# A change to a kernel

A Trainium2 kernel in Tile for eight cores. Each change is traced through the code before it is run; then its result is given, and at the end why.

## The inputs

From the reference program:

~~~python
D_MODEL = 1024
BATCH = 1
SEQ = 1024
DEPTH = 1
NSA_HEADS = 8
NSA_KV_GROUPS = 2
NSA_HEAD_DIM = 64
NSA_REP = NSA_HEADS // NSA_KV_GROUPS
N_BRANCH = 3
CMP_BLOCK = 32
CMP_STRIDE = 16
CMP_HIDDEN = 256
SLC_BLOCK = 64
SLC_TOPK = 16
WINDOW = 512
Q_BLOCK = 128
RET_HEADS = 4
RET_HEAD_DIM = 128
RET_CHUNK = 128
ROPE_BASE = 10000.0
NSA_WIDTH = NSA_HEADS * NSA_HEAD_DIM
NSA_KV_WIDTH = NSA_KV_GROUPS * NSA_HEAD_DIM
RET_WIDTH = RET_HEADS * RET_HEAD_DIM
MIX_WIDTH = NSA_WIDTH + RET_WIDTH
SPLIT_SIZES = (NSA_WIDTH, 2 * N_BRANCH * NSA_KV_WIDTH, NSA_HEADS * N_BRANCH, 3 * RET_WIDTH, RET_WIDTH)
IN_WIDTH = NSA_WIDTH + 2 * N_BRANCH * NSA_KV_WIDTH + NSA_HEADS * N_BRANCH + 3 * RET_WIDTH + RET_WIDTH
D_FF = 2816
PLE_DIM = 256
N_LN = 4
ALPHA = (2.0 * DEPTH) ** 0.25
BETA = (8.0 * DEPTH) ** -0.25
LN_EPS = 1e-5
NEG = -1e30
kernel_name = "hybrid_nsa_retention_macaron_deepnorm"
_drawn_inputs = setup_float32
def setup_float32(seed: int = 0) -> dict:
    key = jax.random.key(0)
    ks = jax.random.split(key, 16)
    f32 = jnp.float32
    nrm = lambda k, shape, s: jax.random.normal(k, shape, f32) * s
    return {
        "x": nrm(ks[0], (BATCH, SEQ, D_MODEL), 1.0),
        "p": nrm(ks[1], (DEPTH, BATCH, SEQ, PLE_DIM), 1.0),
        "ffn_w13": nrm(ks[2], (DEPTH, 2, D_MODEL, 2 * D_FF), D_MODEL ** -0.5),
        "ffn_w2": nrm(ks[3], (DEPTH, 2, D_FF, D_MODEL), BETA * D_FF ** -0.5),
        "w_in": nrm(ks[4], (DEPTH, D_MODEL, IN_WIDTH), D_MODEL ** -0.5),
        "cmp_pos": nrm(ks[5], (DEPTH, 2, CMP_BLOCK, NSA_HEAD_DIM), 0.1),
        "cmp_w1": nrm(ks[6], (DEPTH, 2, CMP_BLOCK * NSA_HEAD_DIM, CMP_HIDDEN), (CMP_BLOCK * NSA_HEAD_DIM) ** -0.5),
        "cmp_w2": nrm(ks[7], (DEPTH, 2, CMP_HIDDEN, NSA_HEAD_DIM), CMP_HIDDEN ** -0.5),
        "ret_gn_g": 1.0 + nrm(ks[8], (DEPTH, RET_WIDTH), 0.02),
        "ret_gn_b": nrm(ks[9], (DEPTH, RET_WIDTH), 0.02),
        "w_out": nrm(ks[10], (DEPTH, MIX_WIDTH, D_MODEL), BETA * MIX_WIDTH ** -0.5),
        "w_ple": nrm(ks[11], (DEPTH, PLE_DIM, D_MODEL), BETA * PLE_DIM ** -0.5),
        "w_ple_gate": nrm(ks[12], (DEPTH, D_MODEL, D_MODEL), D_MODEL ** -0.5),
        "ln_g": 1.0 + nrm(ks[13], (DEPTH, N_LN, D_MODEL), 0.02),
        "ln_b": nrm(ks[14], (DEPTH, N_LN, D_MODEL), 0.02),
    }
def setup_float32(seed=0):
    import zlib
    import numpy as np
    out = dict(_drawn_inputs(seed))
    spreads = {}
    factors = {'cmp_pos': 6.196, 'ret_gn_g': 8.0, 'ret_gn_b': 8.0}
    for name, (base, spread) in spreads.items():
        noise = np.random.default_rng([zlib.crc32(name.encode()), seed]).standard_normal(out[name].shape)
        drawn = base * np.exp(spread * noise) if base else spread * noise
        out[name] = __import__('jax').numpy.asarray(drawn.astype(out[name].dtype))
    for name, factor in factors.items():
        out[name] = (out[name] * factor).astype(out[name].dtype)
    return out
def setup_inputs():
    return {k: jnp.asarray(v).astype(jnp.bfloat16) for k, v in setup_float32(0).items()}
~~~

## The kernel

This version passes the check below. Parts that the changes do not touch are left out, as marked.

~~~python
import ml_dtypes
# ... lines 2 to 7 stand in the diff
ALU = mybir.AluOpType
AX = mybir.AxisListType
ALL = ("core_a", "core_b", "hbm")
NEG = -1e30
ALPHA = 2.0 ** 0.25
EPS = 1e-5
DFF = 2816
C_KT, C_RAW, C_V, C_ST, C_END = 0, 256, 512, 772, 1284
def input_shard_spec():
    return {"x": (None, ALL, None), "p": (None, None, ALL, None)}
def _tables():
    f = np.float32
    i = np.arange(128, dtype=np.float64)
    gamma = 1.0 - np.exp2(-5.0 - np.arange(4, dtype=np.float64))
    freqs = (10000.0 ** (-np.arange(0, 128, 2, dtype=np.float32) / 128)).astype(f)
    tab = np.zeros((8, 128, 276), f)
    cm = np.zeros((8, 128, 4, 63), f)
    pad = np.zeros((8, 1, 2, 4, 128), f)
    for n in range(8):
        pos = (128 * n + np.arange(128)).astype(f)
        ang = pos[:, None] * freqs[None, :]
        sc = 128.0 ** -0.5
        tab[n, :, 0:64] = np.cos(ang)
        tab[n, :, 64:128] = np.sin(ang)
        tab[n, :, 128:192] = np.cos(ang) * sc
        tab[n, :, 192:256] = np.sin(ang) * sc
        gch = gamma ** 128
        tab[n, :, 256:260] = gamma[None, :] ** (127 - i[:, None]) * gch[None, :] ** (-n)
        tab[n, :, 260:264] = gamma[None, :] ** (i[:, None] + 1) * gch[None, :] ** (n - 1)
        tab[n, 65:73, 264] = np.where(np.arange(8) >= n, NEG, 0.0)
        tab[n, :, 265:273] = (np.arange(8) < n).astype(f)[None, :]
        last = np.arange(63) * 16 + 31
        cm[n] = np.where(last[None, :] <= pos[:, None], 0.0, NEG)[:, None, :]
        for b in range(4):
            if n - 4 + b < 0:
                pad[n, :, :, b, :] = 1.0
    dec = np.where(i[None, :, None] - i[:, None, None] >= 0, 1.0, 0.0)
    dec = np.stack([np.where(i[None, :] >= i[:, None], g ** (i[None, :] - i[:, None]), 0.0) for g in gamma], 1)
# ... lines 46 to 52 stand in the diff
    b = ml_dtypes.bfloat16
    return (tab, dec.astype(f).reshape(128, 512), stat.astype(b), cm.reshape(8, 128, 252).astype(b),
            ind.reshape(8, 2048).astype(b), pad.reshape(8, 1, 1024).astype(b))
def kernel(tc, ins, outs):
    nc = tc.nc
    groups = [list(range(8))]
    tab_np, dec_np, stat_np, cm_np, ind_np, pad_np = _tables()
    d_tab = nc.inline_tensor(tab_np, name="c_tab")
    d_dec = nc.inline_tensor(dec_np, name="c_dec")
    d_stat = nc.inline_tensor(stat_np, name="c_stat")
    d_cm = nc.inline_tensor(cm_np, name="c_cm")
    d_ind = nc.inline_tensor(ind_np, name="c_ind")
    d_pad = nc.inline_tensor(pad_np, name="c_pad")
    x, p, out = ins["x"], ins["p"], outs[0]
    V, S, G, T = nc.vector, nc.scalar, nc.gpsimd, nc.tensor
    with tc.sbuf_pool(name="const", bufs=1) as cp, tc.sbuf_pool(name="wts", bufs=8) as wp, \
            tc.sbuf_pool(name="act", bufs=1) as ap, tc.sbuf_pool(name="rot", bufs=2) as rp:
        pid = nc.sync.partition_id()
# ... lines 71 to 83 stand in the diff
            nc.sync.dma_start(out=v, in_=src)
# ... lines 85 to 102 stand in the diff
                T.transpose(pt[:, k, :], src[:, k * 128:(k + 1) * 128], ident)
            h = (n + 1) // 2
# ... lines 105 to 152 stand in the diff
        lnb = cp.tile([128, 4096], BF, name="lnb")
        gng = cp.tile([128, 512], BF, name="gng")
        gnb = cp.tile([128, 512], BF, name="gnb")
        tab = cp.tile([128, 276], F32, name="tab")
        dec = cp.tile([128, 512], F32, name="dec")
        cm4 = cp.tile([128, 252], BF, name="cm4")
        w2c = cp.tile([128, 2, 2, 64], BF, name="w2c")
        posr = cp.tile([32, 128], BF, name="posr")
        posT = cp.tile([128, 32], BF, name="posT")
        pbias = cp.tile([128, 4], F32, name="pbias")
        G.dma_start(out=tab[:], in_=d_tab[bass.ds(gpid, 1), :, :].rearrange("o p c -> (o p) c"))
        G.dma_start(out=cm4[:], in_=d_cm[bass.ds(gpid, 1), :, :].rearrange("o p c -> (o p) c"))
        G.dma_start(out=dec[:], in_=d_dec[:, :])
# ... lines 166 to 171 stand in the diff
        G.dma_start(out=gnb[:], in_=ins["ret_gn_b"][0].partition_broadcast(128))
        mine = ap.tile([128, C_END], BF, name="mine")
        recv = ap.tile([128, 12, C_END], BF, name="recv")
        G.memset(recv[:, 0:4, :], 0.0)
        kslc = ap.tile([128, 2, 1024], BF, name="kslc")
        kwin = ap.tile([128, 2, 512], BF, name="kwin")
        vwin = ap.tile([128, 4, 130], BF, name="vwin")
        kown = ap.tile([128, 4, 128], BF, name="kown")
        kcmp = ap.tile([128, 2, 63], BF, name="kcmp")
        vcmp = ap.tile([63, 2, 65], BF, name="vcmp")
        qs = ap.tile([128, 8, 128], BF, name="qs")
# ... lines 183 to 196 stand in the diff
            class PA:
                def tile(self, shape, dt, name, tag):
                    return psA.tile(shape, dt, name=name, tag=tag, bufs={"mm": 4, "y": 1, "tp": 2}[tag])
# ... lines 200 to 210 stand in the diff
                pp = ps.tile([128, 512], F32, name="pp", tag="mm")
                for k in range(8):
                    T.matmul(pp[:, 0:n], lhsT=x1T[:, k, :], rhs=w[:, k, :], start=(k == 0), stop=(k == 7))
                return pp
            pkv = proj(512, 512)
            kvn = ap.tile([128, 512], BF, name="kvn")
            S.copy(kvn[:], pkv[:])
            pt = ps.tile([128, 8, 128], BF, name="tpp", tag="tp")
            for a in range(4):
                src = kvn[:, a * 64:(a + 1) * 64].unsqueeze(1).to_broadcast([128, 2, 64])
                dup = rp.tile([128, 2, 64], BF, name="dup")
                V.tensor_copy(dup[:], src)
                T.transpose(pt[:, a, :], dup[:].rearrange("p a b -> p (a b)"), ident)
            raw = mine[:, C_RAW:C_V].rearrange("p (a j) -> p a j", a=4)
            pe = pt[:, 0:4, :].rearrange("p a (j s) -> p a j s", s=2)
            V.tensor_copy(raw[0:64], pe[0:64, :, :, 0])
            S.copy(raw[64:128], pe[64:128, :, :, 1])
            vv = mine[:, C_V:C_ST].rearrange("p (b g d) -> p b g d", b=2, g=2)
# ... lines 229 to 231 left out
            S.copy(kwn[:], pwin[:, 0:128])
            V.tensor_copy(vv[:, 1, :, 0:64], pwin[:, 128:256].rearrange("p (g d) -> p g d", g=2))
            gate = ap.tile([128, 24], F32, name="gate")
            S.activation(gate[:], pwin[:, 256:280], ACT.Tanh, scale=0.5)
            V.tensor_scalar(gate[:], gate[:], 0.5, 0.5, ALU.mult, ALU.add)
            pt = ps.tile([128, 8, 128], BF, name="tpp", tag="tp")
            for g in range(2):
                T.transpose(pt[0:64, g, :], kvn[:, 256 + g * 64:320 + g * 64], ident)
                T.transpose(pt[64:128, 2 + g, :], kwn[:, g * 64:g * 64 + 64], ident)
            V.tensor_copy(mine[0:64, 0:256].rearrange("p (a b) -> p a b", a=2), pt[0:64, 0:2, :])
            V.tensor_copy(mine[64:128, 0:256].rearrange("p (a b) -> p a b", a=2), pt[64:128, 2:4, :])
            S.copy(kown[0:64, 0:2, :], pt[0:64, 0:2, :])
            S.copy(kown[0:64, 2:4, :], pt[64:128, 2:4, :])
            def rotate(pp, co, dst):
                xs = pp[:].rearrange("p (h t d) -> p h t d", h=4, t=2)
                cos = tab[:, co:co + 64].unsqueeze(1).to_broadcast([128, 4, 64])
                sin = tab[:, co + 64:co + 128].unsqueeze(1).to_broadcast([128, 4, 64])
                t1 = rp.tile([128, 4, 2, 64], F32, name="rt1")
                t2 = rp.tile([128, 4, 2, 64], F32, name="rt2")
# ... lines 251 to 257 left out
            def scale_heads(dst, src, c):
                V.tensor_tensor(dst[:].rearrange("p (h d) -> p h d", h=4), src[:].rearrange("p (h d) -> p h d", h=4),
                                tab[:, c:c + 4].unsqueeze(2).to_broadcast([128, 4, 128]), ALU.mult)
# ... lines 261 to 265 left out
            S.copy(vr[:], proj(2328, 512)[:])
            pst = ps.tile([128, 512], F32, name="pst", tag="mm")
            for h in range(4):
                sl = slice(h * 128, (h + 1) * 128)
                T.matmul(pst[:, sl], lhsT=kz[:, sl], rhs=vr[:, sl], start=(h == 0), stop=True, skip_group_check=True)
            S.copy(mine[:, C_ST:C_END], pst[:])
            with tc.collective(replica_groups=groups, shared_outs=[recv[:]], sems=1) as cc:
                (rs,) = cc.sems
                inc = cc.remote_dma_broadcast_einops(recv[:, 4:12, :], mine[:], remote_sem=rs, repeat="R p f -> S p R f")
                cc.wait_inc(rs, inc, acquire=[recv[:]])
            pq = proj(0, 512)
            qn = ap.tile([128, 512], BF, name="qn")
            S.mul(qn[:], pq[:], 0.125)
            pt = ps.tile([128, 8, 128], BF, name="tpp", tag="tp")
            for h in range(8):
                T.transpose(pt[0:64, h, :], qn[:, h * 64:(h + 1) * 64], ident)
            V.tensor_copy(qs[0:64], pt[0:64])
            V.tensor_copy(qw[0:64], qs[0:64])
            G.tensor_copy(qc[0:64], qs[0:64])
            qr = ap.tile([128, 512], BF, name="qr")
            rotate(proj(1304, 512), 0, qr)
            qx = ap.tile([128, 512], BF, name="qx")
            scale_heads(qx, qr, 260)
            qrT = ap.tile([128, 4, 128], BF, name="qrT")
            krT = ap.tile([128, 4, 128], BF, name="krT")
            qxT = ap.tile([128, 4, 128], BF, name="qxT")
            transpose_to(ps, qr, 4, qrT)
            transpose_to(ps, kr, 4, krT)
            transpose_to(ps, qx, 4, qxT)
            pg = proj(2840, 512)
            th = ap.tile([128, 512], F32, name="th")
            S.activation(th[:], pg[:], ACT.Tanh, scale=0.5)
            sg = ap.tile([128, 512], F32, name="sg")
            V.scalar_tensor_tensor(sg[:], th[:], 1.0, pg[:], ALU.add, ALU.mult)
            w1c = [wload(ins["cmp_w1"][0, kv].rearrange("(c p) n -> p c n", p=128)) for kv in range(2)]
            pt = ps.tile([128, 8, 128], BF, name="tpp", tag="tp")
            T.transpose(pt[:, 0, 0:32], posr[:], ident[0:32, 0:32])
            V.tensor_copy(posT[:], pt[:, 0, 0:32])
            pb = ps.tile([128, 512], F32, name="pb", tag="mm")
            for kv in range(2):
                for hf in range(2):
                    for c in range(16):
                        T.matmul(pb[:, kv * 2 + hf:kv * 2 + hf + 1], lhsT=w1c[kv][:, c, hf * 128:(hf + 1) * 128],
                                 rhs=posT[:, kv * 16 + c:kv * 16 + c + 1], start=(kv + hf + c == 0), stop=(c == 15),
# ... lines 310 to 335 stand in the diff
                    for c in range(16):
                        rhs = x2[:, kv * 2:kv * 2 + 2, c:c + 8 * 62 + 1:8]
                        T.matmul(ph[:, o:o + 126], lhsT=w1c[kv][:, c, hf * 128:(hf + 1) * 128], rhs=rhs,
# ... lines 339 to 519 stand in the diff
~~~

## The check

Each version is built for the chip and then run in the instruction-level simulator with its race detector on. The run must end, and the outputs must be finite and agree with the reference within bounds. A version can fail by a data race, a semaphore race, a deadlock, NaN or inf, wrong values, a read of memory that it has not written, or a refusal by the build. The simulator fills memory that was never written with NaN and refuses most reads of bytes that still belong to an earlier tile. Tile gives a tile its slot at its first write; tiles of one tag take their slots in the order in which the code first writes them, while other ready work may be reordered; a deadlock over slots is found when the kernel is built.

## Change 1, to the kernel above

~~~diff
--- before.py
+++ after.py
@@ -2,6 +2,7 @@
 import numpy as np
 import concourse.bass as bass
 from concourse import mybir
+from concourse.libnrt import PhysicalAddress, get_dma_mask_from_physical, logical_to_physical_core_id
 BF = mybir.dt.bfloat16
 F32 = mybir.dt.float32
 ACT = mybir.ActivationFunctionType
@@ -46,7 +47,11 @@
     eye4 = np.tile(np.eye(128, dtype=f), (1, 4))
     tri = np.where(np.arange(128)[None, :] > np.arange(128)[:, None], NEG, 0.0).astype(f)
     tri2 = np.where(np.arange(128)[None, :] > np.arange(128)[:, None], 0.0, NEG).astype(f)
-    stat = np.concatenate([eye4, np.tile(tri, (1, 4)), tri2], 1)
+    res = []
+    for c in (ALPHA, 2 * ALPHA):
+        hi = np.float32(np.float32(c).astype(ml_dtypes.bfloat16))
+        res += [np.eye(128, dtype=f) * hi, np.eye(128, dtype=f) * (f(c) - hi)]
+    stat = np.concatenate([eye4, np.tile(tri, (1, 4)), tri2] + res, 1)
     ind = np.zeros((8, 2, 8, 128), f)
     for r in range(8):
         ind[r, :, r, :] = 1.0
@@ -71,13 +76,14 @@
         gpid = nc.gpsimd.partition_id()
         xt = ap.tile([128, 1024], BF, name="x0")
         nc.sync.dma_start(out=xt[:], in_=x[0, :, :])
-        stat = cp.tile([128, 1152], BF, name="stat")
+        stat = cp.tile([128, 1664], BF, name="stat")
         nc.sync.dma_start(out=stat[:], in_=d_stat[:, :])
         ident = stat[:, 0:128]
         eye4 = stat[:, 0:512]
         tri4 = stat[:, 512:1024]
         tri = stat[:, 512:640]
         tri2 = stat[:, 1024:1152]
+        cres = [[stat[:, 1152 + 256 * i + 128 * j:1280 + 256 * i + 128 * j] for j in range(2)] for i in range(2)]
         def wload(src):
             t = wp.tile([128, 4096], BF, name="w")
             v = t[:, 0:src.shape[1] * src.shape[2]].rearrange("p (k c) -> p k c", k=src.shape[1])
@@ -85,18 +91,6 @@
             return v
         def kxn(w):
             return w.rearrange("(k p) c -> p k c", p=128)
-        def w13_loads(f):
-            w = kxn(ins["ffn_w13"][0, f])
-            res = []
-            for c in range(0, DFF, 512):
-                n = min(512, DFF - c)
-                res.append((n, wload(w[:, :, c:c + n]), wload(w[:, :, DFF + c:DFF + c + n])))
-                if c == 512 * 1:
-                    pass
-            return res
-        def w2_loads(f):
-            w = kxn(ins["ffn_w2"][0, f])
-            return [wload(w[:, k:min(k + 4, 22), :]) for k in range(0, 22, 4)]
         def transpose_to(psp, src, n, dst, tag="tp"):
             pt = psp.tile([128, 8, 128], BF, name="tpp", tag=tag)
             for k in range(n):
@@ -105,48 +99,69 @@
             V.tensor_copy(dst[:, 0:h, :], pt[:, 0:h, :])
             if n > h:
                 S.copy(dst[:, h:n, :], pt[:, h:n, :])
-        def ffn_mm(psp, xT, f):
+        def residual(y, xres, ci):
+            for j in range(2):
+                sl = slice(j * 512, (j + 1) * 512)
+                for i in range(2):
+                    T.matmul(y[:, sl], lhsT=cres[ci][i], rhs=xres[:, sl], start=(i == 0), stop=False)
+        def ffn_mm(psp, xT, xres, f):
             y = psp.tile([128, 1024], F32, name="y", tag="y")
             hT = ap.tile([128, 22, 128], BF, name="hT")
-            wa = w13_loads(f)
-            w2 = w2_loads(f)
-            k0 = 0
-            for n, a_w, u_w in wa:
+            w13 = kxn(ins["ffn_w13"][0, f])
+            w2 = kxn(ins["ffn_w2"][0, f])
+            chunks = []
+            for c in range(0, DFF, 512):
+                n = min(512, DFF - c)
+                chunks.append((c // 128, n, wload(w13[:, :, c:c + n]), wload(w13[:, :, DFF + c:DFF + c + n]),
+                               wload(w2[:, c // 128:(c + n) // 128, :])))
+            for k0, n, a_w, u_w, w2t in chunks:
                 pa = psp.tile([128, 512], F32, name="pa", tag="mm")
                 pu = psp.tile([128, 512], F32, name="pu", tag="mm")
                 for k in range(8):
                     T.matmul(pa[:, 0:n], lhsT=xT[:, k, :], rhs=a_w[:, k, :], start=(k == 0), stop=(k == 7))
                 for k in range(8):
                     T.matmul(pu[:, 0:n], lhsT=xT[:, k, :], rhs=u_w[:, k, :], start=(k == 0), stop=(k == 7))
+                if k0 == 0:
+                    residual(y, xres, 1)
                 sa = rp.tile([128, 512], BF, name="sa")
                 S.activation(sa[:, 0:n], pa[:, 0:n], ACT.Silu)
                 h = rp.tile([128, 512], BF, name="h")
                 V.tensor_tensor(h[:, 0:n], sa[:, 0:n], pu[:, 0:n], ALU.mult)
-                transpose_to(psp, h, n // 128, hT[:, k0:k0 + n // 128, :])
-                for k in range(k0, k0 + n // 128):
-                    for j in range(2):
-                        T.matmul(y[:, j * 512:(j + 1) * 512], lhsT=hT[:, k, :],
-                                 rhs=w2[k // 4][:, k % 4, j * 512:(j + 1) * 512],
-                                 start=(k == 0), stop=(k == 21))
-                k0 += n // 128
+                nk = n // 128
+                transpose_to(psp, h, nk, hT[:, k0:k0 + nk, :])
+                for j in range(2):
+                    for k in range(nk):
+                        T.matmul(y[:, j * 512:(j + 1) * 512], lhsT=hT[:, k0 + k, :], rhs=w2t[:, k, j * 512:(j + 1) * 512],
+                                 start=False, stop=(k0 + k == 21))
             return y
-        def layer_norm(y, xres, c, eps, idx, dst):
-            r = ap.tile([128, 1024], F32, name="ln_r")
+        def normalize(y, eps, dst):
             st = rp.tile([128, 2, 6], F32, name="ln_st")
             for j in range(2):
-                sl = slice(j * 512, (j + 1) * 512)
-                V.scalar_tensor_tensor(r[:, sl], xres[:, sl], c, y[:, sl], ALU.mult, ALU.add)
-                V.bn_stats(st[:, j, :], r[:, sl])
+                V.bn_stats(st[:, j, :], y[:, j * 512:(j + 1) * 512])
             mv = rp.tile([128, 4], F32, name="ln_mv")
             V.bn_aggr(mv[:, 0:2], st[:].rearrange("p a b -> p (a b)"))
-            V.tensor_scalar(mv[:, 2:3], mv[:, 1:2], eps, None, ALU.add)
-            G.tensor_tensor(mv[:, 3:4], mv[:, 2:3], mhalf[:, 0:1], ALU.pow)
+            G.tensor_scalar(mv[:, 2:3], mv[:, 1:2], eps, -0.5, ALU.add, ALU.pow)
+            V.tensor_scalar(dst[:, 0:512], y[:, 0:512], mv[:, 0:1], mv[:, 2:3], ALU.subtract, ALU.mult)
+            G.tensor_scalar(mv[:, 3:4], mv[:, 0:1], mv[:, 2:3], -1.0, ALU.mult, ALU.mult)
+            S.activation(dst[:, 512:1024], y[:, 512:1024], ACT.Identity, bias=mv[:, 3:4], scale=mv[:, 2:3])
+        def layer_norm(psp, y, eps, idx, dst, dT):
             xh = ap.tile([128, 1024], BF, name="ln_xh")
+            normalize(y, eps, xh)
+            pt = psp.tile([128, 8, 128], BF, name="tpp", tag="tp")
+            for k in range(8):
+                T.transpose(pt[:, k, :], xh[:, k * 128:(k + 1) * 128], ident)
+                gc, bc = gbT[:, idx * 8 + k:idx * 8 + k + 1], gbT[:, 32 + idx * 8 + k:33 + idx * 8 + k]
+                if k % 2 == 0:
+                    V.tensor_scalar(dT[:, k, :], pt[:, k, :], gc, bc, ALU.mult, ALU.add)
+                else:
+                    S.activation(dT[:, k, :], pt[:, k, :], ACT.Identity, bias=bc, scale=gc)
+            affine(xh, idx, dst)
+        def affine(xh, idx, dst):
             for j in range(2):
                 sl = slice(j * 512, (j + 1) * 512)
-                V.tensor_scalar(xh[:, sl], r[:, sl], mv[:, 0:1], mv[:, 3:4], ALU.subtract, ALU.mult)
-                V.tensor_tensor(xh[:, sl], xh[:, sl], lng[:, idx * 1024 + j * 512: idx * 1024 + (j + 1) * 512], ALU.mult)
-                V.tensor_tensor(dst[:, sl], xh[:, sl], lnb[:, idx * 1024 + j * 512: idx * 1024 + (j + 1) * 512], ALU.add)
+                gl = slice(idx * 1024 + j * 512, idx * 1024 + (j + 1) * 512)
+                V.tensor_tensor(xh[:, sl], xh[:, sl], lng[:, gl], ALU.mult)
+                V.tensor_tensor(dst[:, sl], xh[:, sl], lnb[:, gl], ALU.add)
         mhalf = cp.tile([128, 4], F32, name="mhalf")
         G.memset(mhalf[:], -0.5)
         lng = cp.tile([128, 4096], BF, name="lng")
@@ -166,6 +181,10 @@
         for kv in range(2):
             G.dma_start(out=w2c[:, kv], in_=ins["cmp_w2"][0, kv].rearrange("(a p) d -> p a d", p=128))
         G.dma_start(out=posr[:], in_=ins["cmp_pos"][0].rearrange("v (c s) d -> (v c) (s d)", s=2))
+        lnr = cp.tile([64, 128], BF, name="lnr")
+        gbT = cp.tile([128, 64], F32, name="gbT")
+        G.dma_start(out=lnr[0:32], in_=ins["ln_g"][0].rearrange("l (k p) -> (l k) p", p=128))
+        G.dma_start(out=lnr[32:64], in_=ins["ln_b"][0].rearrange("l (k p) -> (l k) p", p=128))
         G.dma_start(out=lng[:], in_=ins["ln_g"][0].rearrange("l d -> (l d)").partition_broadcast(128))
         G.dma_start(out=lnb[:], in_=ins["ln_b"][0].rearrange("l d -> (l d)").partition_broadcast(128))
         G.dma_start(out=gng[:], in_=ins["ret_gn_g"][0].partition_broadcast(128))
@@ -183,14 +202,17 @@
         qw = ap.tile([128, 8, 128], BF, name="qw")
         qc = ap.tile([128, 8, 128], BF, name="qc")
         for t in (kslc, kwin, kown, kcmp):
-            V.memset(t[64:128], 1.0)
+            V.memset(t[64:128], 0.0)
+            V.memset(t[64:65], 1.0)
         G.dma_start(out=kslc[65:73], in_=d_ind[:, :].rearrange("r (g c) -> r g c", g=2))
         G.dma_start(out=kwin[65:66], in_=d_pad[bass.ds(gpid, 1), :, :].rearrange("o p (g c) -> (o p) g c", g=2))
         V.memset(vcmp[:], 1.0)
         V.memset(qs[64:128], 1.0)
-        V.tensor_scalar(qs[64:96], qs[64:96], tab[64:96, 264:265], None, ALU.mult)
+        V.tensor_scalar(qs[64:128], qs[64:128], tab[64:128, 264:265], None, ALU.mult)
         V.memset(qw[64:128], NEG)
         V.memset(qw[64:65], 0.0)
+        nmz = ap.tile([128, 24, 65], BF, name="nmz")
+        G.memset(nmz[:], 0.0)
         V.memset(qc[64:128], 0.0)
         V.memset(mine[:, C_V:C_ST], 1.0)
         with tc.psum_pool(name="psA", bufs=1) as psA:
@@ -200,11 +222,13 @@
             ps = PA()
             xT = ap.tile([128, 8, 128], BF, name="xT")
             transpose_to(ps, xt, 8, xT)
-            y = ffn_mm(ps, xT, 0)
+            pt = ps.tile([128, 8, 128], BF, name="tpp", tag="tp")
+            T.transpose(pt[:, 0, 0:64], lnr[:], ident[0:64, 0:64])
+            V.tensor_copy(gbT[:], pt[:, 0, 0:64])
+            y = ffn_mm(ps, xT, xt, 0)
             x1 = ap.tile([128, 1024], BF, name="x1")
-            layer_norm(y, xt, 2 * ALPHA, 4 * EPS, 0, x1)
             x1T = ap.tile([128, 8, 128], BF, name="xT")
-            transpose_to(ps, x1, 8, x1T)
+            layer_norm(ps, y, 4 * EPS, 0, x1, x1T)
             w_in = kxn(ins["w_in"][0])
             def proj(c0, n):
                 w = wload(w_in[:, :, c0:c0 + n])
@@ -310,26 +334,112 @@
                                  skip_group_check=True)
             V.tensor_copy(pbias[:], pb[:, 0:4])
         with tc.psum_pool(name="psB", bufs=1) as psB:
-            def st_tile(shape=(128, 512), dt=F32):
-                return psB.tile(list(shape), dt, name="stp", tag="st", bufs=2)
-            def sn_tile():
-                return psB.tile([128, 1024], F32, name="snp", tag="sn", bufs=2)
+            def pst_(tag):
+                return psB.tile([128, 512], F32, name="b_" + tag, tag=tag, bufs={"sn": 2, "st": 3, "pv": 2, "ms": 1}[tag])
             oall = ap.tile([128, 1024], BF, name="oall")
-            oacc = ap.tile([128, 8, 64], F32, name="oacc")
+            obr = ap.tile([128, 3, 8, 64], F32, name="obr")
+            mxp = ap.tile([128, 3, 8, 3], F32, name="mxp")
             mxs = ap.tile([128, 3, 8], F32, name="mxs")
-            mx2 = ap.tile([128, 3, 8], F32, name="mx2")
-            nm = ap.tile([128, 3, 8], BF, name="nm")
-            V.tensor_copy(kslc[0:64].rearrange("p g (r t) -> p r g t", r=8),
-                          recv[0:64, 4:12, 0:256].rearrange("p r (g t) -> p r g t", g=2))
+            def own_scores(q, ko, br):
+                for g in range(2):
+                    sn = pst_("sn")
+                    for h in range(4):
+                        T.matmul(sn[:, h * 128:(h + 1) * 128], lhsT=q[:, g * 4 + h, :], rhs=kown[:, ko + g, :],
+                                 start=(h == 0), stop=False, skip_group_check=True)
+                    T.matmul(sn[:], lhsT=ident, rhs=tri4, start=False, stop=True, skip_group_check=True)
+                    V.tensor_reduce(mxp[:, br, g * 4:(g + 1) * 4, 0], sn[:].rearrange("p (h k) -> p h k", h=4), AX.X, ALU.max)
+            def put_max(br, g, q, n):
+                hs = slice(g * 4, (g + 1) * 4)
+                if n > 1:
+                    V.tensor_reduce(mxs[:, br, hs], mxp[:, br, hs, 0:n], AX.X, ALU.max)
+                V.tensor_scalar(nmz[:, br * 8 + g * 4:br * 8 + g * 4 + 4, 64], mxs[:, br, hs], -1.0, None, ALU.mult)
+                pm = pst_("ms")
+                for h in range(4):
+                    T.matmul(pm[0:65, h * 128:(h + 1) * 128], lhsT=nmz[:, br * 8 + g * 4 + h, :], rhs=ident,
+                             start=(h == 0), stop=True, skip_group_check=True)
+                pmv = pm[64:65, :].rearrange("p (h t) -> p h t", h=4)
+                V.tensor_copy(q[64:65, g * 4:g * 4 + 2, :], pmv[:, 0:2])
+                S.copy(q[64:65, g * 4 + 2:g * 4 + 4, :], pmv[:, 2:4])
+            def attend(br, g, q, tl, nkeys=128):
+                pv = pst_("pv")
+                for i, (kk, msk, vt) in enumerate(tl):
+                    st = pst_("st")
+                    T.matmul(st[0:nkeys, :], lhsT=kk, rhs=q[:, g * 4:(g + 1) * 4, :], start=True, stop=msk is None)
+                    if msk is not None:
+                        T.matmul(st[0:nkeys, :], lhsT=msk, rhs=eye4, start=False, stop=True)
+                    pt = rp.tile([128, 512], BF, name="pT", bufs=4)
+                    S.activation(pt[0:nkeys, :], st[0:nkeys, :], ACT.Exp)
+                    for h in range(4):
+                        T.matmul(pv[:, h * 65:(h + 1) * 65], lhsT=pt[0:nkeys, h * 128:(h + 1) * 128], rhs=vt,
+                                 start=(i == 0 and h == 0), stop=(i == len(tl) - 1), skip_group_check=True)
+                o = pv[:, 0:260].rearrange("p (h d) -> p h d", h=4)
+                rec = rp.tile([128, 4], F32, name="rec")
+                if br == 0:
+                    den = rp.tile([128, 4], F32, name="den")
+                    V.tensor_scalar(den[:], o[:, :, 64], 1e-30, None, ALU.max)
+                    V.reciprocal(rec[:], den[:])
+                else:
+                    V.reciprocal(rec[:], o[:, :, 64])
+                V.tensor_tensor(rec[:], rec[:], gate[:].rearrange("p (g h b) -> p g h b", g=2, b=3)[:, g, :, br], ALU.mult)
+                hs = slice(g * 4, (g + 1) * 4)
+                V.tensor_tensor(obr[:, br, hs], o[:, :, 0:64], rec[:].unsqueeze(2).to_broadcast([128, 4, 64]), ALU.mult)
+                if br == 0:
+                    G.tensor_tensor(obr[:, 1, hs], obr[:, 1, hs], obr[:, 0, hs], ALU.add)
+                elif br == 2:
+                    V.tensor_tensor(oall[:, g * 256:(g + 1) * 256].rearrange("p (h d) -> p h d", h=4),
+                                    obr[:, 1, hs], obr[:, 2, hs], ALU.add)
+            own_scores(qs, 0, 1)
+            own_scores(qw, 2, 2)
+            pi = pst_("sn")
+            for h in range(4):
+                T.matmul(pi[:, h * 128:(h + 1) * 128], lhsT=krT[:, h, :], rhs=qrT[:, h, :], start=(h == 0), stop=True,
+                         skip_group_check=True)
+            inn = ap.tile([128, 512], BF, name="inn")
+            V.tensor_tensor(inn[:], pi[:], dec[:], ALU.mult)
+            im = ap.tile([128, 8, 128], BF, name="im")
+            for m in range(8):
+                G.tensor_scalar(im[:, m, :], ident, tab[:, 265 + m:266 + m], None, ALU.mult)
+            for g in range(2):
+                dst = kslc[0:64, g, :].rearrange("p (r t) -> p r t", r=8)
+                src = recv[0:64, 4:12, g * 128:(g + 1) * 128]
+                if g == 0:
+                    V.tensor_copy(dst[:, 0:4], src[:, 0:4])
+                    V.tensor_copy(dst[:, 4:8], src[:, 4:8])
+                else:
+                    S.copy(dst, src)
+            x2 = ap.tile([128, 4, 512], BF, name="x2")
+            for kv in range(2):
+                G.tensor_copy(x2[:, 2 * kv:2 * kv + 2].rearrange("p a (r j) -> p r a j", r=8),
+                              recv[:, 4:12, C_RAW + 128 * kv:C_RAW + 128 * (kv + 1)].rearrange("p r (a j) -> p r a j", a=2))
             for g in range(2):
                 nc.sync.dma_start(out=kwin[0:64, g, :].rearrange("p (b t) -> p b t", b=4),
                                   in_=recv[64:128, bass.ds(pid, 4), g * 128:(g + 1) * 128])
             nc.sync.dma_start(out=vwin[:], in_=recv[:, bass.ds(pid, 4), C_V + 130:C_ST])
-            x2 = ap.tile([128, 4, 512], BF, name="x2")
-            G.tensor_copy(x2[:].rearrange("p a (r j) -> p r a j", r=8),
-                          recv[:, 4:12, C_RAW:C_V].rearrange("p r (a j) -> p r a j", a=4))
+            def sel_scores(g):
+                for h in range(4):
+                    for j in range(2):
+                        sn = pst_("sn")
+                        T.matmul(sn[:], lhsT=qs[:, g * 4 + h, :], rhs=kslc[:, g, j * 512:(j + 1) * 512], start=True, stop=True)
+                        V.tensor_reduce(mxp[:, 1, g * 4 + h, 1 + j:2 + j], sn[:], AX.X, ALU.max)
+                put_max(1, g, qs, 3)
+            def sel_attend(g):
+                attend(1, g, qs, [(kown[:, g, :], tri, mine[:, C_V + g * 65:C_V + g * 65 + 65])] +
+                       [(kslc[:, g, b * 128:(b + 1) * 128], None, recv[:, 4 + b, C_V + g * 65:C_V + g * 65 + 65])
+                        for b in range(8)])
+            def win_scores(g):
+                for h in range(4):
+                    sn = pst_("sn")
+                    T.matmul(sn[:, 0:128], lhsT=ident, rhs=tri2, start=True, stop=False, skip_group_check=True)
+                    T.matmul(sn[:], lhsT=qw[:, g * 4 + h, :], rhs=kwin[:, g, :], start=False, stop=True, skip_group_check=True)
+                    V.tensor_reduce(mxp[:, 2, g * 4 + h, 1:2], sn[:], AX.X, ALU.max)
+                put_max(2, g, qw, 2)
+            def win_attend(g):
+                attend(2, g, qw, [(kown[:, 2 + g, :], tri, mine[:, C_V + 130 + g * 65:C_V + 195 + g * 65])] +
+                       [(kwin[:, g, b * 128:(b + 1) * 128], tri2 if b == 0 else None, vwin[:, b, g * 65:g * 65 + 65])
+                        for b in range(4)])
+            sel_scores(0)
             hid = ap.tile([128, 4, 126], BF, name="hid")
-            ph = st_tile()
+            ph = pst_("st")
             for kv in range(2):
                 for hf in range(2):
                     o = (kv * 2 + hf) * 126
@@ -339,181 +449,123 @@
                                  start=(o == 0 and c == 0), stop=(c == 15), skip_group_check=True)
                     S.activation(hid[:, kv * 2 + hf, :], ph[:, o:o + 126], ACT.Gelu_apprx_tanh,
                                  bias=pbias[:, kv * 2 + hf:kv * 2 + hf + 1])
-            pc = st_tile()
+            sel_scores(1)
+            sel_attend(0)
+            pc = pst_("sn")
             for hf in range(2):
                 T.matmul(pc[0:64, 0:126], lhsT=w2c[:, 0, hf, :], rhs=hid[:, hf, :], start=(hf == 0), stop=(hf == 1))
             V.tensor_copy(kcmp[0:64], pc[0:64, 0:126].rearrange("p (g c) -> p g c", g=2))
-            pc = st_tile()
+            pc = pst_("sn")
             for g in range(2):
                 for hf in range(2):
                     T.matmul(pc[0:63, g * 64:(g + 1) * 64], lhsT=hid[:, 2 + hf, g * 63:(g + 1) * 63], rhs=w2c[:, 1, hf, :],
                              start=(g + hf == 0), stop=(hf == 1), skip_group_check=True)
             V.tensor_copy(vcmp[:, :, 0:64], pc[0:63, 0:128].rearrange("p (g c) -> p g c", g=2))
-            def put_max(br, q):
-                V.tensor_scalar(nm[:, br, :], mxs[:, br, :], -1.0, None, ALU.mult)
-                for g in range(2):
-                    pm = st_tile()
-                    for h in range(4):
-                        T.matmul(pm[64:65, h * 128:(h + 1) * 128], lhsT=nm[:, br, g * 4 + h:g * 4 + h + 1], rhs=ident,
-                                 start=(h == 0), stop=True, skip_group_check=True)
-                    (V.tensor_copy if g else S.copy)(q[64:65, g * 4:(g + 1) * 4, :],
-                                                     pm[64:65, :].rearrange("p (h t) -> p h t", h=4))
-            def own_scores(q, ko, br, dst):
-                for g in range(2):
-                    sn = st_tile()
-                    for h in range(4):
-                        T.matmul(sn[:, h * 128:(h + 1) * 128], lhsT=q[0:65, g * 4 + h, :], rhs=kown[0:65, ko + g, :],
-                                 start=(h == 0), stop=False, skip_group_check=True)
-                    T.matmul(sn[:], lhsT=ident, rhs=tri4, start=False, stop=True, skip_group_check=True)
-                    V.tensor_reduce(dst[:, br, g * 4:(g + 1) * 4], sn[:].rearrange("p (h k) -> p h k", h=4), AX.X, ALU.max)
-            def attend(br, q, tiles, nkeys=128):
-                pv = psB.tile([128, 2, 512], F32, name="pv", tag="pv")
-                for g in range(2):
-                    tl = tiles(g)
-                    for i, (kk, msk, vt) in enumerate(tl):
-                        st = st_tile()
-                        K = kk.shape[0]
-                        T.matmul(st[0:nkeys, :], lhsT=kk, rhs=q[0:K, g * 4:(g + 1) * 4, :], start=True, stop=msk is None)
-                        if msk is not None:
-                            T.matmul(st[0:nkeys, :], lhsT=msk, rhs=eye4, start=False, stop=True)
-                        pt = rp.tile([128, 512], BF, name="pT", bufs=4)
-                        S.activation(pt[0:nkeys, :], st[0:nkeys, :], ACT.Exp)
-                        for h in range(4):
-                            T.matmul(pv[:, g, h * 65:(h + 1) * 65], lhsT=pt[0:nkeys, h * 128:(h + 1) * 128], rhs=vt,
-                                     start=(i == 0 and h == 0), stop=(i == len(tl) - 1), skip_group_check=True)
-                o = pv[:, :, 0:260].rearrange("p g (h d) -> p g h d", h=4)
-                rec = rp.tile([128, 2, 4], F32, name="rec")
-                den = rp.tile([128, 2, 4], F32, name="den")
-                V.tensor_scalar(den[:], o[:, :, :, 64], 1e-30, None, ALU.max)
-                V.reciprocal(rec[:], den[:])
-                V.tensor_tensor(rec[:], rec[:], gate[:].rearrange("p (g h b) -> p g h b", g=2, b=3)[:, :, :, br], ALU.mult)
-                for g in range(2):
-                    rb = rec[:, g, :].unsqueeze(2).to_broadcast([128, 4, 64])
-                    acc = oacc[:, g * 4:(g + 1) * 4, :]
-                    if br == 0:
-                        V.tensor_tensor(acc, o[:, g, :, 0:64], rb, ALU.mult)
-                    else:
-                        tmp = rp.tile([128, 4, 64], F32, name="otmp")
-                        V.tensor_tensor(tmp[:], o[:, g, :, 0:64], rb, ALU.mult)
-                        if br == 1:
-                            V.tensor_tensor(acc, acc, tmp[:], ALU.add)
-                        else:
-                            V.tensor_tensor(oall[:, g * 256:(g + 1) * 256].rearrange("p (h d) -> p h d", h=4),
-                                            acc, tmp[:], ALU.add)
-            for g in range(2):
-                sn = st_tile()
-                for h in range(4):
-                    T.matmul(sn[:, h * 63:(h + 1) * 63], lhsT=qc[0:65, g * 4 + h, :], rhs=kcmp[0:65, g, :],
-                             start=(h == 0), stop=False, skip_group_check=True)
-                T.matmul(sn[:, 0:252], lhsT=ident, rhs=cm4[:], start=False, stop=True, skip_group_check=True)
-                V.tensor_reduce(mx2[:, 0, g * 4:(g + 1) * 4], sn[:, 0:252].rearrange("p (h k) -> p h k", h=4), AX.X, ALU.max)
-            V.tensor_scalar(mxs[:, 0, :], mx2[:, 0, :], -1e25, None, ALU.max)
-            put_max(0, qc)
-            attend(0, qc, lambda g: [(kcmp[0:65, g, :], cm4[:, 0:63], vcmp[:, g, :])], 63)
-            own_scores(qs, 0, 1, mx2)
-            for h in range(8):
-                sn = sn_tile()
-                for j in range(2):
-                    T.matmul(sn[:, j * 512:(j + 1) * 512], lhsT=qs[0:73, h, :], rhs=kslc[0:73, h // 4, j * 512:(j + 1) * 512],
-                             start=True, stop=True)
-                V.tensor_reduce(mxs[:, 1, h:h + 1], sn[:], AX.X, ALU.max)
-            V.tensor_tensor(mxs[:, 1, :], mxs[:, 1, :], mx2[:, 1, :], ALU.max)
-            put_max(1, qs)
-            attend(1, qs, lambda g: [(kown[0:65, g, :], tri, mine[:, C_V + g * 65:C_V + g * 65 + 65])] +
-                   [(kslc[0:73, g, b * 128:(b + 1) * 128], None, recv[:, 4 + b, C_V + g * 65:C_V + g * 65 + 65]) for b in range(8)])
-            own_scores(qw, 2, 2, mx2)
-            for hp in range(4):
-                sn = sn_tile()
-                for j in range(2):
-                    h = hp * 2 + j
-                    T.matmul(sn[:, j * 512:j * 512 + 128], lhsT=ident, rhs=tri2, start=True, stop=False, skip_group_check=True)
-                    T.matmul(sn[:, j * 512:(j + 1) * 512], lhsT=qw[0:66, h, :], rhs=kwin[0:66, h // 4, :], start=False,
-                             stop=True, skip_group_check=True)
-                V.tensor_reduce(mxs[:, 2, hp * 2:hp * 2 + 2], sn[:].rearrange("p (h k) -> p h k", h=2), AX.X, ALU.max)
-            V.tensor_tensor(mxs[:, 2, :], mxs[:, 2, :], mx2[:, 2, :], ALU.max)
-            put_max(2, qw)
-            attend(2, qw, lambda g: [(kown[0:65, 2 + g, :], tri, mine[:, C_V + 130 + g * 65:C_V + 195 + g * 65])] +
-                   [(kwin[0:66, g, b * 128:(b + 1) * 128], tri2 if b == 0 else None, vwin[:, b, g * 65:g * 65 + 65]) for b in range(4)])
-            pi = st_tile()
-            for h in range(4):
-                T.matmul(pi[:, h * 128:(h + 1) * 128], lhsT=krT[:, h, :], rhs=qrT[:, h, :], start=(h == 0), stop=True,
-                         skip_group_check=True)
-            inn = ap.tile([128, 512], BF, name="inn")
-            V.tensor_tensor(inn[:], pi[:], dec[:], ALU.mult)
-            pst = st_tile()
+            pst = pst_("sn")
             for m in range(8):
-                T.matmul(pst[:], lhsT=mid[m], rhs=recv[:, 4 + m, C_ST:C_END], start=(m == 0), stop=(m == 7)) if False else None
-                im = rp.tile([128, 128], BF, name="im")
-                G.tensor_scalar(im[:], ident, tab[:, 265 + m:266 + m], None, ALU.mult)
-                T.matmul(pst[:], lhsT=im[:], rhs=recv[:, 4 + m, C_ST:C_END], start=(m == 0), stop=(m == 7))
+                T.matmul(pst[:], lhsT=im[:, m, :], rhs=recv[:, 4 + m, C_ST:C_END], start=(m == 0), stop=(m == 7))
             sp = ap.tile([128, 512], BF, name="sp")
             S.copy(sp[:], pst[:])
-            po = st_tile()
+            po = pst_("sn")
             for h in range(4):
                 sl = slice(h * 128, (h + 1) * 128)
                 T.matmul(po[:, sl], lhsT=inn[:, sl], rhs=vr[:, sl], start=(h == 0), stop=False, skip_group_check=True)
                 T.matmul(po[:, sl], lhsT=qxT[:, h, :], rhs=sp[:, sl], start=False, stop=True, skip_group_check=True)
             gst = rp.tile([128, 4, 6], F32, name="gst")
-            gmv = rp.tile([128, 4, 4], F32, name="gmv")
+            gmv = rp.tile([128, 4, 3], F32, name="gmv")
             for h in range(4):
                 V.bn_stats(gst[:, h, :], po[:, h * 128:(h + 1) * 128])
                 V.bn_aggr(gmv[:, h, 0:2], gst[:, h, :])
-            V.tensor_scalar(gmv[:, :, 2], gmv[:, :, 1], EPS, None, ALU.add)
-            G.tensor_tensor(gmv[:, :, 3], gmv[:, :, 2], mhalf[:], ALU.pow)
+            G.tensor_scalar(gmv[:, :, 2], gmv[:, :, 1], EPS, -0.5, ALU.add, ALU.pow)
             on = ap.tile([128, 512], F32, name="on", tag="th")
             for h in range(4):
-                V.tensor_scalar(on[:, h * 128:(h + 1) * 128], po[:, h * 128:(h + 1) * 128], gmv[:, h, 0:1], gmv[:, h, 3:4],
+                V.tensor_scalar(on[:, h * 128:(h + 1) * 128], po[:, h * 128:(h + 1) * 128], gmv[:, h, 0:1], gmv[:, h, 2:3],
                                 ALU.subtract, ALU.mult)
-            V.tensor_tensor(on[:], on[:], gng[:], ALU.mult)
-            V.tensor_tensor(on[:], on[:], gnb[:], ALU.add)
-            V.scalar_tensor_tensor(oall[:, 512:1024], on[:], 0.5, sg[:], ALU.mult, ALU.mult)
+            G.tensor_tensor(on[:], on[:], gng[:], ALU.mult)
+            G.tensor_tensor(on[:], on[:], gnb[:], ALU.add)
+            G.tensor_tensor(oall[:, 512:1024], on[:], sg[:], ALU.mult)
+            win_scores(0)
+            for g in range(2):
+                sn = pst_("sn")
+                for h in range(4):
+                    T.matmul(sn[:, h * 63:(h + 1) * 63], lhsT=qc[:, g * 4 + h, :], rhs=kcmp[:, g, :],
+                             start=(h == 0), stop=False, skip_group_check=True)
+                T.matmul(sn[:, 0:252], lhsT=ident, rhs=cm4[:], start=False, stop=True, skip_group_check=True)
+                V.tensor_reduce(mxp[:, 0, g * 4:(g + 1) * 4, 0], sn[:, 0:252].rearrange("p (h k) -> p h k", h=4), AX.X, ALU.max)
+                V.tensor_scalar(mxs[:, 0, g * 4:(g + 1) * 4], mxp[:, 0, g * 4:(g + 1) * 4, 0], -1e25, None, ALU.max)
+                put_max(0, g, qc, 1)
+            sel_attend(1)
+            for g in range(2):
+                attend(0, g, qc, [(kcmp[:, g, :], cm4[:, 0:63], vcmp[:, g, :])], 63)
+            win_scores(1)
+            win_attend(0)
+            win_attend(1)
         with tc.psum_pool(name="psC", bufs=1) as psC:
             class PC:
                 def tile(self, shape, dt, name, tag):
                     return psC.tile(shape, dt, name=name, tag=tag, bufs={"mm": 4, "y": 1, "tp": 2}[tag])
             ps = PC()
-            oT = ap.tile([128, 8, 128], BF, name="xT")
-            transpose_to(ps, oall, 8, oT)
-            def dense(lT, w, nk):
-                pw = ps.tile([128, 1024], F32, name="y", tag="y")
-                for k in range(nk):
-                    for j in range(2):
-                        T.matmul(pw[:, j * 512:(j + 1) * 512], lhsT=lT[:, k, :], rhs=w[k // 4][:, k % 4, j * 512:(j + 1) * 512],
-                                 start=(k == 0), stop=(k == nk - 1))
-                return pw
-            wo = kxn(ins["w_out"][0])
-            y = dense(oT, [wload(wo[:, 0:4, :]), wload(wo[:, 4:8, :])], 8)
-            x2n = ap.tile([128, 1024], BF, name="x2n")
-            layer_norm(y, x1, ALPHA, EPS, 1, x2n)
-            x2T = ap.tile([128, 8, 128], BF, name="xT")
-            transpose_to(ps, x2n, 8, x2T)
-            y = ffn_mm(ps, x2T, 1)
-            x3 = ap.tile([128, 1024], BF, name="x3", tag="x0")
-            layer_norm(y, x2n, 2 * ALPHA, 4 * EPS, 2, x3)
-            x3T = ap.tile([128, 8, 128], BF, name="xT")
-            transpose_to(ps, x3, 8, x3T)
             pin = ap.tile([128, 256], BF, name="pin")
             nc.sync.dma_start(out=pin[:], in_=p[0, 0])
+            oT = ap.tile([128, 8, 128], BF, name="xT")
+            wo = kxn(ins["w_out"][0])
+            wot = [wload(wo[:, 0:4, :]), wload(wo[:, 4:8, :])]
+            y = ps.tile([128, 1024], F32, name="y", tag="y")
+            residual(y, x1, 0)
+            for k0, n in ((4, 4), (0, 2), (2, 2)):
+                transpose_to(ps, oall[:, k0 * 128:(k0 + n) * 128], n, oT[:, k0:k0 + n, :])
+                for j in range(2):
+                    for k in range(k0, k0 + n):
+                        T.matmul(y[:, j * 512:(j + 1) * 512], lhsT=oT[:, k, :], rhs=wot[k // 4][:, k % 4, j * 512:(j + 1) * 512],
+                                 start=False, stop=(k == 3))
+            x2n = ap.tile([128, 1024], BF, name="x2n")
+            x2T = ap.tile([128, 8, 128], BF, name="x2T")
+            layer_norm(ps, y, EPS, 1, x2n, x2T)
+            y = ffn_mm(ps, x2T, x2n, 1)
             pT = ap.tile([128, 2, 128], BF, name="pT2")
             transpose_to(ps, pin, 2, pT)
             wpl = wload(kxn(ins["w_ple"][0]))
             wg = kxn(ins["w_ple_gate"][0])
             wgt = [wload(wg[:, 0:4, :]), wload(wg[:, 4:8, :])]
-            e = ap.tile([128, 1024], F32, name="e", tag="x2")
-            pg = dense(x3T, wgt, 8)
+            x3 = ap.tile([128, 1024], BF, name="x3", tag="x0")
+            x3T = ap.tile([128, 8, 128], BF, name="x3T", tag="xT")
+            layer_norm(ps, y, 4 * EPS, 2, x3, x3T)
+            pes, pgs = [], []
             for j in range(2):
                 sl = slice(j * 512, (j + 1) * 512)
                 pe = ps.tile([128, 512], F32, name="pe", tag="mm")
                 for k in range(2):
                     T.matmul(pe[:], lhsT=pT[:, k, :], rhs=wpl[:, k, sl], start=(k == 0), stop=(k == 1))
+                pes.append(pe)
+            for j in range(2):
+                sl = slice(j * 512, (j + 1) * 512)
+                pg = ps.tile([128, 512], F32, name="pg", tag="mm")
+                for k in range(8):
+                    T.matmul(pg[:], lhsT=x3T[:, k, :], rhs=wgt[k // 4][:, k % 4, sl], start=(k == 0), stop=(k == 7))
+                pgs.append(pg)
+            y = ps.tile([128, 1024], F32, name="y", tag="y")
+            residual(y, x3, 1)
+            e = ap.tile([128, 1024], BF, name="e", tag="x2")
+            for j in range(2):
+                sl = slice(j * 512, (j + 1) * 512)
                 sg2 = rp.tile([128, 512], F32, name="sg2")
-                S.activation(sg2[:], pg[:, sl], ACT.Tanh, scale=0.5)
-                V.scalar_tensor_tensor(e[:, sl], sg2[:], 1.0, pe[:], ALU.add, ALU.mult)
+                S.activation(sg2[:], pgs[j][:], ACT.Tanh, scale=0.5)
+                V.scalar_tensor_tensor(e[:, sl], sg2[:], 1.0, pes[j][:], ALU.add, ALU.mult)
+                T.matmul(y[:, sl], lhsT=ident, rhs=e[:, sl], start=False, stop=True)
             fin = ap.tile([128, 1024], BF, name="fin", tag="oall")
-            layer_norm(e, x3, 2 * ALPHA, 4 * EPS, 3, fin)
+            xh = ap.tile([128, 1024], BF, name="ln_xh")
+            normalize(y, 4 * EPS, xh)
+            affine(xh, 3, fin)
             allout = ap.tile([128, 8, 1024], BF, name="allout", tag="recv")
             with tc.collective(replica_groups=groups, shared_outs=[allout[:]], sems=1) as cc:
-                (rs,) = cc.sems
-                inc = cc.remote_dma_broadcast_einops(allout[:], fin[:], remote_sem=rs, repeat="R p f -> S p R f")
-                cc.wait_inc(rs, inc, acquire=[allout[:]])
-            nc.sync.dma_start(out=out[0].rearrange("(r p) d -> p r d", p=128), in_=allout[:])
+                for arm in tc.SwitchCoreId([mybir.EngineType.Pool], n=512):
+                    me = arm.logical % 8
+                    phys = [logical_to_physical_core_id(arm.logical - me + r, arm.node_id_4, trn_type="TRN2") for r in range(8)]
+                    masks = [get_dma_mask_from_physical(q, phys[0]) for q in phys]
+                    pa = PhysicalAddress.from_phys(phys[0])
+                    cc.remote_dma(allout[:, me, :], fin[:], remote_sem=cc.sems[0], pid=pa.pnc, routing_id=pa.rid,
+                                  dma_engine_mask=masks[me])
+                    if me == 0:
+                        cc.wait_inc(cc.sems[0], sum(bin(m).count("1") for m in masks), acquire=[allout[:]])
+            with tc.If(pid == 0):
+                nc.sync.dma_start(out=out[0].rearrange("(r p) d -> p r d", p=128), in_=allout[:])
~~~

### Trace

1. Hunks in order.
- Import of `PhysicalAddress` and the core-id helpers.
- `stat` grows from 1152 to 1664 columns with four scaled identities (hi and lo of ALPHA and of 2*ALPHA), named `cres`.
- `w13_loads` and `w2_loads` go; `residual` and a new `ffn_mm` use the "w" slots and the `y` banks.
- `layer_norm` is split into `normalize`, `affine` and a transposed write into `dT`; `lnr` and `gbT` are new.
- The pads of `kslc`, `kwin`, `kown`, `kcmp` become 0.0 with row 64 at 1.0; `qs[64:128]` is scaled; `nmz` is new.
- psB is rewritten with tags sn, st, pv, ms.
- The retention tail moves to G.
- psC uses `residual`, `pes`, `pgs`.
- The final gather goes to core 0 through `remote_dma`.

2. `stat` widths: eye4 512, tri 512, tri2 128, then 4*128 = 512, total 1664. `cres[1][1]` ends at 1280+256+128 = 1664. The list is (ALPHA, 2*ALPHA), so index 0 is ALPHA and index 1 is 2*ALPHA. Calls: both FFNs use 1 with `4 * EPS`, w_out uses 0 with `EPS`, the last uses 1 with `4 * EPS`. These match the removed arguments of `layer_norm`.

3. Does `residual` open the `y` group correctly? `y` is 1024 fp32, two banks. For j=0, i=0 start clears bank 0, i=1 accumulates; j=1 does bank 1. It is issued at `k0 == 0` before any `start=False` matmul into y. The last stop is at `k0 + k == 21`: chunk 5 has k0=20, n=256, nk=2, k=1. Matmuls complete in program order, so every accumulate finds its bits set. In w_out the order (4,4),(0,2),(2,2) ends at k=3, the stop. Sound.

4. Weight slots: six chunks of three loads, 18 against 8 slots. Load 9 takes the slot of chunk 0's `a_w`, whose matmuls need only loads 1 and 2 and `xT`. Chunk 0's third load is w2, freed after chunk 0's y matmuls. Consumption follows load order, so no cycle. The w2 slice has at most 4*1024 = 4096 elements and fits.

5. `normalize`: V and S read PSUM, and G touches only `mv` in SBUF, with fp32 [128,1] scalars. `mv[:, 2:3]` is rstd and `mv[:, 3:4]` is -mean*rstd, so the S half gives (y-mean)*rstd. `gbT`: row l*8+k of `lnr` becomes column idx*8+k, and the bias sits at 32 beyond; `lnr` is fully written by two DMAs. `affine` rewrites `xh` in place after the transposes read it, and Tile tracks that order.

6. Full 128-row contraction: are rows 66 to 127 defined? For `kslc`, row 64 is 1, rows 65 to 72 come from `ind`, and the rest is 0. `qs` rows are 1.0 times `tab[64:128, 264]`, which is nonzero only in 65:73, so row 64 is 0 as needed before the max. `qw` rows 66 up hold NEG, against 0.0 in `kwin` and `kown`: product 0, finite. `kown` row 65 is 0 against NEG. `qc` rows are 0. All contributions are as before.

7. psB banks: 2+3+2+1 = 8, one bank each. `put_max` writes 65 rows of `pm` and reads row 64; `nmz` is zero except column 64, so row 64 is -max transposed. `q[64:65]` of group g is written after that group's scores read it. Column counts of `mxp`: branch 1 fills 0,1,2; branch 2 fills 0,1; branch 0 fills 0 and sets `mxs` from it directly. Each is written before its reduce.

8. Branch sums: `obr[:,1]` is written by `sel_attend(g)` before `attend(0,g)` adds to it, and `win_attend(g)` comes after both. For g=1: sel_attend(1), attend(0,1), win_attend(1). The removed floor on `den` for branches 1 and 2 is harmless, since the own tile holds the diagonal key.

9. `win_scores`: the tri2 matmul starts on columns 0:128 and clears the bank's bits; the second matmul accumulates there and overwrites 128:512, as the Trainium skill's PSUM page states for clear bits. In-order use of the two "sn" slots has each holder released by its own readers.

10. Retention tail. The removed line was `V.scalar_tensor_tensor(oall[:, 512:1024], on[:], 0.5, sg[:], ALU.mult, ALU.mult)`. The new line is `G.tensor_tensor(oall[:, 512:1024], on[:], sg[:], ALU.mult)`. Where does the factor 0.5 go? `th` is `tanh(0.5*pg)` and `sg` is `(th + 1) * pg`, from `V.scalar_tensor_tensor(sg[:], th[:], 1.0, pg[:], ALU.add, ALU.mult)`, which the diff does not alter. silu(x) is 0.5*x*(1+tanh(x/2)), so `sg` is twice silu.

11. Could another place carry the half? `gng` and `gnb` are loaded unscaled by context DMAs. `on` is the normalised `po`, whose scale is fixed by rstd. `oT` is a plain transpose, `wot` loads w_out raw, and `residual(y, x1, 0)` uses ALPHA, not 2*ALPHA, with `EPS`. Nothing compensates: columns 512:1024 of `oall` come out doubled.

12. Size: gng and gnb carry a factor 8, so the retention half is large beside the NSA half. It contributes to the w_out product at about the size of ALPHA*x1 or more. Doubling it alters the mix before the norm, and the norm cannot cancel it, because the residual and NSA parts keep their scale. Every row of the output shifts by a large fraction.

13. The "mm" tag in psC: two `pe` and two `pg` fill 4 slots, freed by the tanh and the scalar_tensor_tensor. `y` is reused after `normalize` read it. The e matmul adds to 2*ALPHA*x3 with e=(1+tanh)*pe, consistent with `4 * EPS`.

14. Final gather: each core sends `fin` to `allout[:, me, :]` on the core at `phys[0]`, and only the `me == 0` arm waits, for the sum of mask bits. `allout` reuses the "recv" slot; `shared_outs` names it as in the replaced broadcast. Only pid 0 writes `out`. How the builder guards readiness, and which cores' outputs are compared, is not printed; no fault is shown.

15. Weighing: structure, slots, banks and initialisation close. The dropped 0.5 is certain on every schedule and gives finite numbers. The gather carries an unresolved but lesser risk. The forecast is a run that ends with values that differ from the reference.

Verdict before the run: it gives wrong values (chance of passing: 4 in 100).

### Result

The version was refused by the build.

~~~text
AssertionError: tensor_scalar on nc.gpsimd: op0=add and op1=pow must each be one of bypass, add, subtract, mult, max, min, is_equal, is_gt, is_ge, is_le, is_lt, the Pool engine's TENSOR_SCALAR op set (neuron-cc: NCC_IXCG966 "Instruction engine check failed (Pool)"; a bit-vector op pair is a Vector-engine-only form there, NCC_IBIR766). not_equal and the bit-vector ops run on nc.vector.tensor_scalar; divide, pow, mod and abs_max on neither engine's tensor_scalar
~~~

## Trying a fix

The message says that `nc.gpsimd` `tensor_scalar` got op0=add and op1=pow, and that pow is in neither engine's `tensor_scalar` set. The change fused the old V add and G `tensor_tensor` power into `G.tensor_scalar(mv[:, 2:3], mv[:, 1:2], eps, -0.5, ALU.add, ALU.pow)` in `normalize`. It repeats the slip for `gmv`. Moving the call to V would be refused too. A repair must keep rstd in `mv[:, 2:3]` and `gmv[:, :, 2]`: V adds epsilon in the variance column, then G raises it by tensor power with `mhalf`, the form that built before. Steps 10 and 11 also found the lost 0.5: `sg` is twice silu, so the `oall[:, 512:1024]` product needs the factor. Its former V instruction restores it, since that form is known to build.

~~~diff
--- before.py
+++ after.py
@@ -141,5 +141,6 @@
             mv = rp.tile([128, 4], F32, name="ln_mv")
             V.bn_aggr(mv[:, 0:2], st[:].rearrange("p a b -> p (a b)"))
-            G.tensor_scalar(mv[:, 2:3], mv[:, 1:2], eps, -0.5, ALU.add, ALU.pow)
+            V.tensor_scalar(mv[:, 1:2], mv[:, 1:2], eps, None, ALU.add)
+            G.tensor_tensor(mv[:, 2:3], mv[:, 1:2], mhalf[:, 0:1], ALU.pow)
             V.tensor_scalar(dst[:, 0:512], y[:, 0:512], mv[:, 0:1], mv[:, 2:3], ALU.subtract, ALU.mult)
             G.tensor_scalar(mv[:, 3:4], mv[:, 0:1], mv[:, 2:3], -1.0, ALU.mult, ALU.mult)
@@ -477,5 +478,6 @@
                 V.bn_stats(gst[:, h, :], po[:, h * 128:(h + 1) * 128])
                 V.bn_aggr(gmv[:, h, 0:2], gst[:, h, :])
-            G.tensor_scalar(gmv[:, :, 2], gmv[:, :, 1], EPS, -0.5, ALU.add, ALU.pow)
+            V.tensor_scalar(gmv[:, :, 1], gmv[:, :, 1], EPS, None, ALU.add)
+            G.tensor_tensor(gmv[:, :, 2], gmv[:, :, 1], mhalf[:], ALU.pow)
             on = ap.tile([128, 512], F32, name="on", tag="th")
             for h in range(4):
@@ -484,5 +486,5 @@
             G.tensor_tensor(on[:], on[:], gng[:], ALU.mult)
             G.tensor_tensor(on[:], on[:], gnb[:], ALU.add)
-            G.tensor_tensor(oall[:, 512:1024], on[:], sg[:], ALU.mult)
+            V.scalar_tensor_tensor(oall[:, 512:1024], on[:], 0.5, sg[:], ALU.mult, ALU.mult)
             win_scores(0)
             for g in range(2):
~~~

Both power calls return to a form the passing kernel used, with `mhalf` still filled by its memset, and nothing reads the variance columns afterwards. The retention half regains its scale. No tile grows. The refusal stopped the build early, so later faults may show: another operand rule, a slot deadlock in psB, or the final gather through `remote_dma` with its wait only in one arm. That gather is the main risk; passing is somewhat likelier than not. Chance of passing: 62 in 100.

The patched version was refused by the build.

~~~text
ValueError: Not enough space for pool "rot" with 21.125 kb per partition, max_allocated=0 in MemoryType.SB. There was 17.15625 kb per partition left
Pool allocated at kernel.py:74
~~~

### A second try, on top of the first

The first try's fault is gone: the build passed the power calls, and a space shortage that they hid now shows. Pool "rot" needs 21.125 kb per partition and 17.15625 kb are left, so 3.96875 kb are missing. Against the old kernel the change widened `stat` and added `nmz`, `obr`, `im` and `x2T`, all ahead of `rot`, for more than it freed. In `rot`, `rt1`, `rt2` and `sg2` are each 512 fp32, 2 kb, in two slots. With `sa` and `h` at 2 kb each, `pT` at 4, `dup` at 0.5 and small tiles at 0.625, that makes 21.125. `sg2` is first written in psC, long after the last `rotate`. Giving it the tag `rt1` frees 4 kb, keeps both buffers and shrinks nothing.

~~~diff
--- before.py
+++ after.py
@@ -551,5 +551,5 @@
             for j in range(2):
                 sl = slice(j * 512, (j + 1) * 512)
-                sg2 = rp.tile([128, 512], F32, name="sg2")
+                sg2 = rp.tile([128, 512], F32, name="sg2", tag="rt1")
                 S.activation(sg2[:], pgs[j][:], ACT.Tanh, scale=0.5)
                 V.scalar_tensor_tensor(e[:, sl], sg2[:], 1.0, pes[j][:], ALU.add, ALU.mult)
~~~

The pool falls to 17.125 kb against 17.15625 kb left, a margin of 0.03125 kb; the listed tiles add up to the printed total, so the count is likely complete. The `rt1` tiles are read out within `rotate`, before any `sg2`, so the shared slots form no cycle. Numbers stay the same. Faults behind the space check, above all the one-arm gather or an unprinted operand rule, remain the larger risk. Chance of passing: 66 in 100.

The patched version passed the check.

The patched version passed, though it was not run on a chip. That confirms the power split and the space saved; the restored 0.5 ran only with them. The patch cures the fault for the check. It gives up G for the last retention product; halving `sg` would keep it there. `sg2` now waits for the `rt1` readers. "read out within `rotate`" guesses at left-out lines, though Tile orders the reuse.

## Why change 1 failed

The rule comes from the message: each op of a Pool `tensor_scalar` must be in a set without pow. The kernel before the change kept -0.5 in a tensor and used `G.tensor_tensor`, a form that takes pow; `mhalf` is still filled with `G.memset(mhalf[:], -0.5)`.

The second fault has its own rule: a pool whose tiles are placed without `offset=` reserves every slot of every tag, whether or not the tiles live at the same time, and the sum must fit in what the open pools before it leave. Tiles of one tag share slots sized to the largest.

On a chip. The build refuses this version, so no program exists and nothing reaches a chip.

The trace in hindsight. Step 5 fell short. It checked that "G touches only `mv` in SBUF, with fp32 [128,1] scalars" and never tested the ops of the call: memory and dtype were checked, and the legality of pow was assumed. Step 10 went through the retention tail without quoting the second such call. The op list is in the message; but the diff showed the sign, removing at both places a V add followed by `G.tensor_tensor(..., ALU.pow)` with a constant tensor `mhalf`, an odd detour if a scalar -0.5 had been allowed.

Steps 4 and 7 counted weight slots and PSUM banks, and step 15 let "structure, slots, banks" close, but no step added up SBUF for the wider and new tiles. The second refusal showed that gap.

Steps 10 to 12 reason soundly from the printed code that the 0.5 is lost. No run shows it, because the build stopped earlier and the first try already restored the factor. Step 14 says that only the `me == 0` arm waits. By default `cc.wait_inc` executes nothing: it declares the count, and the later DMA that reads `allout` is what waits for it. Neither refusal turns on this. Step 15 ranked wrong values first, though a build refusal comes before any value.

To carry over. When a change fuses two instructions into one `tensor_scalar`, check each op against the set which that engine's `tensor_scalar` accepts; that Pool's `tensor_tensor` takes pow does not mean its `tensor_scalar` does. When it also adds or widens tiles, add up the SBUF pools per partition.
